# A change to a kernel

A Trainium2 kernel in Tile for eight cores. Each change is traced through the code before it is run; then its result is given, and at the end why.

## The inputs

From the reference program:

~~~python
D_MODEL = 1024
BATCH = 1
SEQ = 1024
DEPTH = 1
MEM_LEN = 256
HEAD_DIM = 64
N_DIFF_HEADS = 4
DIFF_V_DIM = 2 * HEAD_DIM
N_FOX_HEADS = 8
N_MEM_HEADS = 4
MEM_HEAD_DIM = D_MODEL // N_MEM_HEADS
D_FF = 4 * D_MODEL
N_BUCKETS = 32
MAX_DISTANCE = 128
Q_BLOCK = 128
EPS = 1e-6
DIFF_QK_W = N_DIFF_HEADS * 2 * HEAD_DIM
DIFF_V_W = N_DIFF_HEADS * DIFF_V_DIM
FOX_W = N_FOX_HEADS * HEAD_DIM
IN_SPLITS = [DIFF_QK_W, DIFF_QK_W, DIFF_V_W, FOX_W, FOX_W, FOX_W, N_FOX_HEADS, D_MODEL, D_MODEL]
IN_COLS = int(sum(IN_SPLITS))
IN_OFFSETS = [int(v) for v in np.cumsum(IN_SPLITS)[:-1]]
kernel_name = "hybrid_diff_fox_gated_block"
_drawn_inputs = setup_float32
def setup_float32(seed: int = 0) -> dict:
    key = jax.random.key(0)
    ks = jax.random.split(key, 24)
    n = lambda k, shape, s: jax.random.normal(k, shape, jnp.float32) * s
    gain = lambda k, shape: 1.0 + 0.02 * jax.random.normal(k, shape, jnp.float32)
    L = DEPTH
    return {
        "x": n(ks[0], (BATCH, SEQ, D_MODEL), 1.0),
        "mem": n(ks[1], (BATCH, MEM_LEN, D_MODEL), 1.0),
        "w_in": n(ks[2], (L, D_MODEL, IN_COLS), D_MODEL ** -0.5),
        "b_forget": 3.0 + n(ks[3], (L, N_FOX_HEADS), 1.0),
        "lambda_q1": n(ks[4], (L, HEAD_DIM), 0.1),
        "lambda_k1": n(ks[5], (L, HEAD_DIM), 0.1),
        "lambda_q2": n(ks[6], (L, HEAD_DIM), 0.1),
        "lambda_k2": n(ks[7], (L, HEAD_DIM), 0.1),
        "g_subln": gain(ks[8], (L, DIFF_V_DIM)),
        "rel_bias": n(ks[9], (N_BUCKETS, N_DIFF_HEADS), 0.5),
        "w_diff_out": n(ks[10], (L, DIFF_V_W, D_MODEL), DIFF_V_W ** -0.5),
        "w_fox_out": n(ks[11], (L, FOX_W, D_MODEL), FOX_W ** -0.5),
        "w_o": n(ks[12], (L, D_MODEL, D_MODEL), D_MODEL ** -0.5),
        "g_mix": gain(ks[13], (L, D_MODEL)),
        "g_mem_q": gain(ks[14], (L, D_MODEL)),
        "g_mem_kv": gain(ks[15], (L, D_MODEL)),
        "w_q_mem": n(ks[16], (L, D_MODEL, D_MODEL), D_MODEL ** -0.5),
        "w_kv_mem": n(ks[17], (L, D_MODEL, 2 * D_MODEL), D_MODEL ** -0.5),
        "w_o_mem": n(ks[18], (L, D_MODEL, D_MODEL), D_MODEL ** -0.5),
        "g_mlp": gain(ks[19], (L, D_MODEL)),
        "w1": n(ks[20], (L, D_MODEL, D_FF), D_MODEL ** -0.5),
        "w2": n(ks[21], (L, D_FF, D_MODEL), D_FF ** -0.5),
        "g_final": gain(ks[22], (D_MODEL,)),
    }
def setup_float32(seed=0):
    import zlib
    import numpy as np
    out = dict(_drawn_inputs(seed))
    spreads = {}
    factors = {'lambda_k1': 4.16,
     'lambda_q2': 4.423,
     'g_subln': 6.323,
     'g_mix': 3.188,
     'g_mem_q': 8.0,
     'g_mem_kv': 8.0,
     'g_mlp': 9.74,
     'g_final': 7.952}
    for name, (base, spread) in spreads.items():
        noise = np.random.default_rng([zlib.crc32(name.encode()), seed]).standard_normal(out[name].shape)
        drawn = base * np.exp(spread * noise) if base else spread * noise
        out[name] = __import__('jax').numpy.asarray(drawn.astype(out[name].dtype))
    for name, factor in factors.items():
        out[name] = (out[name] * factor).astype(out[name].dtype)
    return out
def setup_inputs():
    return {k: jnp.asarray(v).astype(jnp.bfloat16) for k, v in setup_float32(0).items()}
~~~

## The kernel

This version passes the check below. Parts that the changes do not touch are left out, as marked.

~~~python
import math
import numpy as np
import ml_dtypes
import concourse.bass as bass
import concourse.tile as tile
from concourse import mybir
from concourse.kernels.custom_comms.operand import DstId, remote_transfer
from concourse.libnrt import PhysicalAddress, get_dma_mask_from_physical, logical_to_physical_core_id
BF = mybir.dt.bfloat16
F32 = mybir.dt.float32
R32 = mybir.dt.float32r
F16 = mybir.dt.float16
AF = mybir.ActivationFunctionType
OP = mybir.AluOpType
AX = mybir.AxisListType
P = 128
D = 1024
NB = 8
EPS = 1e-6
BIG = 1e30
LAMBDA_INIT = 0.8 - 0.6
GROUPS = [list(range(8))]
ARMS = 256
def input_shard_spec():
    return {
        "rel_bias": (None, ("core_a", "core_b")),
        "b_forget": (None, ("core_a", "core_b", "hbm")),
    }
def _bf(a):
    return np.ascontiguousarray(a.astype(ml_dtypes.bfloat16))
def _buckets(dist):
    dist = np.maximum(dist, 0)
    d = np.maximum(dist, 1).astype(np.float32)
    large = 16 + (np.log(d / np.float32(16)) / np.float32(np.log(128 / 16)) * np.float32(16)).astype(np.int32)
    large = np.minimum(large, 31)
    return np.where(dist < 16, dist, large)
def _const_tables():
    eye = np.eye(P, dtype=np.float32)
    anti = eye[::-1].copy()
    k = np.arange(P)
    mask = np.where(k[None, :] >= k[:, None], 0.0, -BIG).astype(np.float32)
    half = np.zeros((P, 4, P), np.float32)
    half[:64, 0:2] = anti.reshape(2, 64, P).transpose(1, 0, 2)
# ... lines 44 to 50 left out
    cb = np.concatenate([eye, sel, half.reshape(P, -1)], axis=1)
    upper = np.where(k[:, None] <= k[None, :], 1.0, 0.0).astype(np.float32)
    cf = np.concatenate([8.0 * upper, np.full((P, P), 8.0, np.float32)], axis=1)
    n = np.arange(384) - 127
    oh = np.zeros((33, 384), np.float32)
    bk = _buckets(n)
    for i, (dd, b) in enumerate(zip(n, bk)):
        if dd < 0:
            oh[32, i] = -BIG
        else:
            oh[b, i] += 8.0
            oh[31, i] -= 8.0
    return _bf(cb), np.ascontiguousarray(cf), _bf(oh)
def kernel(tc, ins, outs):
# ... lines 65 to 70 left out
    gscr = nc.dram_tensor("gscr", [1, 384], BF, kind="Internal")
# ... lines 72 to 74 left out
    const = tc.alloc_tile_pool(name="const", bufs=1)
    wpool = tc.alloc_tile_pool(name="wpool", bufs=9)
    psum = tc.alloc_tile_pool(name="psum", bufs=1, space=bass.MemoryType.PSUM)
    turn = {"n": 0, "split": False}
    def bank(cols, dt, name, scores):
        if not turn["split"]:
            scores = turn["n"] % 4 != 3
            turn["n"] += 1
        return psum.tile([P, cols], dt, tag="s" if scores else "o", bufs=6 if scores else 2, name=name)
    def ps(name, scores=False):
        return bank(512, F32, name, scores)
    def psb(name, dt=F16):
        return bank(1024, dt, name, False)
    early = tc.alloc_tile_pool(name="early", bufs=1)
    gmx = const.tile([8, P], BF, name="gmx")
    nc.scalar.dma_start(out=gmx[:], in_=ins["g_mix"][0].rearrange("(k p) -> k p", p=P))
    ohs = const.tile([33, 384], BF, name="ohs")
    nc.scalar.dma_start(out=ohs[:], in_=oh_d[:, :])
    tabs = const.tile([33, 1], BF, name="tabs")
    nc.vector.memset(tabs[:], 1.0)
    nc.scalar.dma_start(out=tabs[0:32, :], in_=ins["rel_bias"][:, :])
    idt = const.tile([P, P + NB], BF, name="idt")
    nc.scalar.dma_start(out=idt[:], in_=cb_d[:, 0:P + NB])
    identb = idt[:, 0:P]
    xts = [early.tile([P, D], BF, tag="xt", bufs=5, name="xt") for b in range(NB)]
    def load_x(b):
        nc.sync.dma_start(out=xts[b][:], in_=x[b * P:(b + 1) * P, :])
    wb = early.tile([P, NB, 449], BF, tag="wbt", name="wb")
    def wcols(c0, c1, off):
        nc.sync.dma_start(out=wb[:, :, c0:c1], in_=w_in[:, off].rearrange("(k p) c -> p k c", p=P))
# ... lines 105 to 120 left out
    QT = early.tile([P, D], R32, name="QT")
    KT = early.tile([P, D], R32, name="KT")
    Vall = early.tile([P, NB, 3, 65], F16, name="Vall")
    zf = early.tile([P, NB], F32, name="zf")
    rx = early.tile([P, NB], F32, name="rx")
    sx = early.tile([P, NB], F32, name="sx")
    nc.vector.memset(Vall[:, :, :, 64:65], 1.0)
    rcs = early.tile([P, P], BF, name="rcs")
    nc.vector.memset(rcs[:], 0.0)
    cs = early.tile([P, P], BF, name="cs")
    nc.vector.memset(cs[:], 0.0)
    CT = early.tile([P, P], BF, name="CT")
    nmax = early.tile([P, 2, NB], F32, name="nmax")
    mpart = early.tile([P, 2, NB, 2], F32, name="mpart")
    logf = early.tile([P, NB], F32, name="logf")
    incl = early.tile([P, NB], F32, name="incl")
    ones8 = early.tile([P, NB], F32, name="ones8")
    nc.vector.memset(ones8[:], 1.0)
    osend = const.tile([P, NB, 192], F16, name="osend")
    orecv = const.tile([P, NB, 192], F16, name="orecv")
    xTs = [None, None]
    order = {}
    lo, hi = slice(0, 64), slice(64, 128)
    bfor = const.tile([P, 1], BF, name="bfor")
    nc.gpsimd.dma_start(out=bfor[:], in_=ins["b_forget"][0:1, :].broadcast_to((P, 1)))
    cb = const.tile([P, 4 * P], BF, name="cb")
    nc.sync.dma_start(out=cb[:], in_=cb_d[:, P + NB:5 * P + NB])
    cf = const.tile([P, 2 * P], F32, name="cf")
    nc.sync.dma_start(out=cf[:], in_=cf_d[:, :])
    gin = const.tile([25, P], BF, name="gin")
# ... lines 151 to 153 left out
    lqk = const.tile([P, 4, 64], BF, name="lqk")
    for i, nm in enumerate(("lambda_q1", "lambda_k1", "lambda_q2", "lambda_k2")):
        nc.gpsimd.dma_start(out=lqk[:, i, :], in_=ins[nm][0:1, :].broadcast_to((P, 64)))
    gfin = const.tile([P, D], BF, name="gfin")
    ident = const.tile([P, P], F16, name="ident")
# ... lines 159 to 161 left out
    sel = const.tile([P, NB, P], BF, name="sel")
    xown = const.tile([P, D], BF, name="xown")
    nc.sync.dma_start(out=xown[:], in_=x[bass.ds(pid * P, P), :])
    mts = []
    for b in range(2):
        mt = early.tile([P, D], BF, tag="xt", bufs=5, name="mt")
# ... lines 168 to 170 left out
    wkv = early.tile([P, NB, 256], BF, name="wkv")
# ... lines 172 to 175 left out
    def after(op, dep, why):
        tc.add_manual_dep(op.ins, dep.ins.name, mybir.DependencyInfo(mybir.DependencyClass.Sync, mybir.DependencyReason.DATA), reason=why)
        return op
    def behind(op, dep):
        tc.add_manual_dep(op.ins, dep.ins.name, mybir.DependencyInfo(mybir.DependencyClass.NoSync, mybir.DependencyReason.SCHED_ONLY), reason="order")
    def wload(t, src, r0, nk, c0, ncol):
        h = nk // 2
        for i in range(2):
            r = r0 + i * h * P
            d = nc.sync.dma_start(
                out=t[:, i * h:(i + 1) * h, :], in_=src[r:r + h * P, c0:c0 + ncol].rearrange("(k p) c -> p k c", p=P))
            if len(wdmas) == 8:
                after(d, order["p"], "the probabilities have their room")
            if len(wdmas) >= 3:
                tc.add_manual_dep(
                    d.ins, wdmas[-3].ins.name, mybir.DependencyInfo(mybir.DependencyClass.Sync, mybir.DependencyReason.DATA),
                    reason="few weight loads in flight")
            if wdmas:
                tc.add_manual_dep(
                    d.ins, wdmas[-1].ins.name, mybir.DependencyInfo(mybir.DependencyClass.NoSync, mybir.DependencyReason.SCHED_ONLY),
                    reason="weights in the order of use")
            if len(wdmas) == 21:
                after(d, order["osend"], "the exchange of the heads goes first")
            wdmas.append(d)
        return t
    def wchunk(src, r0, nk, c0, ncol, name, pool=None):
        if pool is None:
            t = wpool.tile([P, nk, ncol], BF, tag="w", name=name)
        else:
            t = pool.tile([P, nk, ncol], BF, tag="wl", bufs=3, name=name)
        return wload(t, src, r0, nk, c0, ncol)
# ... lines 207 to 209 left out
    def more_weights():
        big = early.tile([P, 2, NB, 512], BF, tag="big", bufs=2, name="wg23")
        wg.extend(wload(big[:, i], w_in, 0, 8, 3080 + 512 * (2 + i), 512) for i in range(2))
        wo.extend(wchunk(ins["w_o"][0], 512 * i, 4, 0, 1024, "wo") for i in range(2))
        wq.extend(wchunk(ins["w_q_mem"][0], 512 * i, 4, 0, 1024, "wq") for i in range(2))
    wo, wq, wom = [], [], []
    mm = nc.tensor.matmul
    nhalf = const.tile([P, 1], F32, name="nhalf")
    nc.gpsimd.memset(nhalf[:], -0.5)
    epst = const.tile([P, 1], F32, name="epst")
# ... lines 220 to 222 left out
    gcm = const.tile([P, 8], F32, name="gcm")
    nc.vector.tensor_scalar(gcm[:], gps[:, 0:8], 32.0, None, op0=OP.mult)
    g_mix = gcm[:]
    wv = early.tile([P, NB, 193], F16, name="wv")
    wqk = early.tile([P, NB, 256], R32, name="wqk")
    def gain(dst, c0, c1, eng):
        eng.tensor_tensor(dst, wb[:, :, c0:c1], g_mix.unsqueeze(2).broadcast_to((P, 8, c1 - c0)), op=OP.mult)
    def row_sumsq(src, ss):
        junk = early.tile([P, D], BF, tag="junk", bufs=1, name="junk")
        nc.scalar.activation(junk[:], src[:], AF.Square, accum_out=ss)
    def rstd_of(ss, rs, n):
        ms = early.tile([P, n], F32, tag="ms", bufs=3, name="ms")
        nc.vector.tensor_scalar(ms[:], ss, D * EPS, None, op0=OP.add)
        nc.gpsimd.tensor_tensor(rs, ms[:], nhalf[:].broadcast_to((P, n)), op=OP.pow)
    def rms_rows(src):
        ss = early.tile([P, 1], F32, tag="ss", bufs=3, name="ss")
        rs = early.tile([P, 1], F32, tag="rs", bufs=3, name="rs")
        row_sumsq(src, ss[:])
        nc.gpsimd.tensor_scalar(ss[:], ss[:], D * EPS, None, op0=OP.add)
        nc.gpsimd.tensor_tensor(rs[:], ss[:], nhalf[:], op=OP.pow)
        xn = early.tile([P, D], F16, tag="xn", bufs=3, name="xn")
        order["xn"] = nc.gpsimd.tensor_scalar(xn[:], src[:], rs[:], None, op0=OP.mult)
        return xn
    def transp8(src, name, dt=F16):
        t = psb(name, dt)
        for k in range(8):
            nc.tensor.transpose(t[:, k * P:(k + 1) * P], src[:, k * P:(k + 1) * P], identb if dt == BF else ident)
        return t
    def bcast(g):
        return g.unsqueeze(2).broadcast_to((P, 8, P))
    def split2(dst, src, shape, nm):
        nc.vector.tensor_copy(dst(0), src)
        nc.vector.tensor_tensor(dst(1), src, dst(0), op=OP.subtract)
    bf32 = early.tile([P, 1], F32, name="bf32")
    nc.vector.tensor_copy(bf32[:], bfor[:])
    def xT_block(b):
        hb = b // 4
        if b % 4 == 0:
            xTs[hb] = early.tile([P, NB, 512], R32, tag="big", bufs=2, name="xT")
        tp = transp8(xts[b], "tp", BF)
        dst = xTs[hb][:, :, (b % 4) * P:(b % 4 + 1) * P]
        src = tp[:].rearrange("p (k t) -> p k t", k=8)
        if b in (1, 4):
            nc.scalar.activation(dst, src, AF.Copy)
        else:
            nc.vector.tensor_copy(dst, src)
        row_sumsq(xts[b], sx[:, b:b + 1])
    v_acc = {}
    def v_mm(b):
        lc = slice((b % 4) * P, (b % 4 + 1) * P)
        v_acc[b] = acc = ps("v")
        n = 193 if b < 4 else 192
        for k in range(8):
            mm(acc[:, 0:n], lhsT=xTs[b // 4][:, k, lc].bitcast(BF)[:, 1::2], rhs=wv[:, k, 0:n], start=(k == 0), stop=(k == 7))
    def z_late():
        acc = ps("zl")
        for b in range(4):
            for k in range(8):
                mm(acc[:, b:b + 1], lhsT=xTs[1][:, k, b * P:(b + 1) * P].bitcast(BF)[:, 1::2], rhs=wv[:, k, 192:193], start=(k == 0), stop=(k == 7))
        zt = early.tile([P, 4], F32, name="zt")
        nc.vector.tensor_tensor(zt[:], acc[:, 0:4], rx[:, 4:8], op=OP.mult)
        nc.vector.tensor_scalar(zf[:, 4:8], zt[:], bf32[:], None, op0=OP.add)
    def v_evac(b):
        nc.scalar.activation(
            Vall[:, b, :, 0:64], v_acc[b][:, 0:192].rearrange("p (g d) -> p g d", g=3), AF.Copy, scale=rx[:, b:b + 1])
        if b < 4:
            nc.vector.tensor_scalar(zf[:, b:b + 1], v_acc[b][:, 192:193], rx[:, b:b + 1], bf32[:], op0=OP.mult, op1=OP.add)
    qk_acc = {}
    def qk_mm(hb, t):
        for w0 in ((128, 0)[t],):
            acc = ps("qk", scores=(hb == 1 and t == 1))
            qk_acc[hb, t] = acc
            for k in range(8):
                mm(acc[:], lhsT=wqk[:, k, w0:w0 + 128], rhs=xTs[hb][:, k, :], start=(k == 0), stop=(k == 7))
    rbc = early.tile([P, 2, 512], F32, name="rbc")
    def r_rows():
        split2(lambda j: rcs[:, 8 * j:8 * j + 8], rx[:], [8], "spr")
        rtp = ps("rtp")
        mm(rtp[:, 0:P], lhsT=rcs[:], rhs=identb, start=True, stop=True)
        RT = early.tile([P, P], BF, name="RT")
        order["RT"] = nc.vector.tensor_copy(RT[:], rtp[:, 0:P])
        return RT
    rbps = {}
    def r_bcast(RT, hb):
        rbps[hb] = rbp = ps("rbp")
        for b in range(4):
            mm(rbp[:, b * P:(b + 1) * P], lhsT=sel[0:64, 4 * hb + b, :], rhs=RT[0:64, :], start=True, stop=True)
        nc.scalar.activation(rbc[:, hb, :], rbp[:], AF.Copy)
    def qk_evac(hb):
        c = slice(512 * hb, 512 * hb + 512)
        for (dst, t) in ((KT, 0), (QT, 1)):
            order["qk"] = nc.vector.tensor_tensor(dst[:, c], qk_acc[hb, t][:], rbc[:, hb, :], op=OP.mult)
    def forget():
        za = early.tile([P, NB], F32, name="za")
        nc.scalar.activation(za[:], zf[:], AF.Abs)
        ze = early.tile([P, NB], F32, name="ze")
        nc.scalar.activation(ze[:], za[:], AF.Exp, scale=-1.0)
        zl = early.tile([P, NB], F32, name="zl")
        nc.scalar.activation(zl[:], ze[:], AF.Ln, bias=1.0)
        after(nc.vector.scalar_tensor_tensor(logf[:], zf[:], 0.0, zl[:], op0=OP.min, op1=OP.subtract), order["RT"], "no wait before it")
    def cumul_mm():
        cps = ps("cps")
        mm(cps[:, 0:8], lhsT=cf[:, 0:P], rhs=logf[:], start=True, stop=True)
        mm(cps[:, 8:16], lhsT=cf[:, P:2 * P], rhs=logf[:], start=True, stop=True)
        tot = early.tile([P, NB], F32, name="tot")
        after(nc.vector.tensor_copy(tot[:], cps[:, 8:16]), order["qk"], "behind the queries")
        nc.vector.tensor_tensor_scan(incl[:], ones8[:], tot[:], 0.0, op0=OP.mult, op1=OP.add)
        excl = early.tile([P, NB], F32, name="excl")
        nc.vector.tensor_tensor(excl[:], tot[:], incl[:], op=OP.subtract)
        c8 = early.tile([P, NB], F32, name="c8")
        nc.vector.tensor_tensor(c8[:], excl[:], cps[:, 0:8], op=OP.subtract)
        split2(lambda j: cs[:, 64 + 8 * j:64 + 8 * j + 8], c8[:], [8], "spc")
        c8r = early.tile([P, NB], F32, name="c8r")
        nc.vector.tensor_tensor(c8r[:], c8[:], cs[:, 64:72], op=OP.subtract)
        order["cs"] = nc.vector.tensor_tensor(cs[:, 80:88], c8r[:], cs[:, 72:80], op=OP.subtract)
    def cumul_T():
        ctp = ps("ctp")
        mm(ctp[:, 0:P], lhsT=cs[:], rhs=identb, start=True, stop=True)
        nc.scalar.activation(CT[:], ctp[:, 0:P], AF.Copy)
    sbank, ploc, tloc, slots = {}, {}, {}, {"n": 0}
    def scores(units):
        seqs, views = [], []
        for hd in "df":
            t = ps("s" + hd, scores=True)
            rows = lo if hd == "d" else hi
            ops, off = [], 0
            for i, part in units:
                qs = slice(i * P, (i + 1) * P)
                k0 = part * 512
                k1 = min((i + 1) * P, k0 + 512)
                w = k1 - k0
                o = off - k0
                ops.append((off, off + w, QT[rows, qs], KT[rows, k0:k1]))
                if hd == "d":
                    for kb, hc in ((i - 1, 128), (i, 0)):
                        if k0 <= kb * P < k1:
                            for h in range(2):
                                ops.append((o + kb * P, o + kb * P + P, hank[:, h, hc:hc + P], half[lo, h, :]))
                else:
                    if k1 == (i + 1) * P:
                        for h in range(2):
                            ops.append((off + w - P, off + w, half[hi, 2 + h, :], half[hi, h, :]))
                    for kb in range(k0 // P, k1 // P):
                        ops.append((o + kb * P, o + kb * P + P, sel[hi, kb, :], CT[hi, :]))
                views.append((i, part, hd, t[:, off:off + w]))
                sbank.setdefault((i, hd), []).append((t[:, off:off + w], k0, w))
                off += w
            seqs.append((t, ops))
        for n in range(max(len(ops) for _, ops in seqs)):
            for t, ops in seqs:
                if n < len(ops):
                    mm(t[:, ops[n][0]:ops[n][1]], lhsT=ops[n][2], rhs=ops[n][3], start=(n == 0), stop=(n == len(ops) - 1))
        for i, part, hd, v in views:
            u = "df".index(hd)
            nc.vector.tensor_reduce(mpart[:, u, i, part:part + 1], v, axis=AX.X, op=OP.max)
        if units[0][0] < 4:
            iu = slice(units[0][0], units[-1][0] + 1, 2)
            nc.vector.tensor_scalar(nmax[:, :, iu], mpart[:, :, iu, 0], -0.125, None, op0=OP.mult)
        for i, part, hd, v in views:
            u = "df".index(hd)
            if part == 1:
                nc.vector.tensor_scalar(
                    nmax[:, u, i:i + 1], mpart[:, u, i, 0:1], mpart[:, u, i, 1:2], -0.125, op0=OP.max, op1=OP.mult)
    def probs(blocks):
        for i in blocks:
            for u in range(2):
                slot, off = (2 * u + i // 2, 512 * (i % 2)) if i < 4 else (2 * (i % 2) + u, 0)
                ploc[i, "df"[u]] = slots["t"][:, slot, off:off + (i + 1) * P]
        for part in range(2):
            for i in blocks:
                for u in range(2):
                    for v, k0, w in sbank[i, "df"[u]][part:part + 1]:
                        order["p"] = nc.scalar.activation(ploc[i, "df"[u]][:, k0:k0 + w], v, AF.Exp, scale=0.125, bias=nmax[:, u, i:i + 1])
    def probs_T(blocks, hd, scalar=False):
        t = psb("pT")
        slot = 4 + slots["n"] % 4
        slots["n"] += 1
        dst = slots["t"][:, slot, :]
        n = 0
        for i in blocks:
            for h in hd:
                tloc[i, h] = dst[:, n * P:(n + i + 1) * P]
                for j in range(i + 1):
                    nc.tensor.transpose(t[:, n * P:(n + 1) * P], ploc[i, h][:, j * P:(j + 1) * P], ident)
                    n += 1
        if scalar:
            nc.scalar.activation(dst[:, 0:n * P], t[:, 0:n * P], AF.Copy)
        else:
            nc.vector.tensor_copy(dst[:, 0:n * P], t[:, 0:n * P])
    def pv(blocks):
        o = ps("o")
        nb = len(blocks)
        seq = []
        for n, i in enumerate(blocks):
            for j in range(i + 1):
                seq.append((195 * n, 195 * n + 130, tloc[i, "d"][:, j * P:(j + 1) * P], Vall[:, j, 0:2, :].rearrange("p a b -> p (a b)"), j == 0, j == i))
            for j in range(i + 1):
                seq.append((195 * n + 130, 195 * n + 195, tloc[i, "f"][:, j * P:(j + 1) * P], Vall[:, j, 2, :], j == 0, j == i))
        for c0, c1, l, r, a, b in seq:
            mm(o[:, c0:c1], lhsT=l, rhs=r, start=a, stop=b)
        o3 = o[:, 0:195 * nb].rearrange("p (g d) -> p g d", g=3 * nb)
        rc = early.tile([P, 6, 1], F32, tag="rc", bufs=2, name="rc")
        nc.vector.reciprocal(rc[:, 0:3 * nb], o3[:, :, 64:65])
        order["osend"] = nc.vector.tensor_tensor(
            osend[:, blocks[0]:blocks[0] + nb, :].rearrange("p n (g d) -> p (n g) d", g=3), o3[:, :, 0:64],
            rc[:, 0:3 * nb].broadcast_to((P, 3 * nb, 64)), op=OP.mult)
    with tc.manual_schedule(engines={mybir.EngineType.PE, mybir.EngineType.Activation}):
        xT_block(0)
        vps = ps("vps")
        mm(vps[0:1, 0:384], lhsT=tabs[:], rhs=ohs[:], start=True, stop=True)
        grow = const.tile([1, 384], BF, name="grow")
        nc.vector.tensor_copy(grow[:], vps[0:1, 0:384])
        nc.gpsimd.dma_start(out=gscr[:, :], in_=grow[:])
        nc.gpsimd.tensor_copy(sel[:], idt[:, P:P + NB].unsqueeze(2).broadcast_to((P, NB, P)))
        hank = const.tile([64, 2, 256], BF, name="hank")
# ... lines 438 to 449 left out
        gcol = const.tile([P, 25], F32, name="gcol")
        nc.vector.tensor_copy(gcol[:], gps[:, 0:25])
        gkv32 = const.tile([P, 8], F32, name="gkv32")
        nc.vector.tensor_scalar(gkv32[:], gcol[:, 8:16], 32.0, None, op0=OP.mult)
        g_mq, _, g_mlp = (gcol[:, 8 * i:8 * i + 8] for i in range(3))
        g_kv = gkv32[:]
        g_sub = gcol[:, 24:25]
        lpr = const.tile([P, 2, 64], F32, name="lpr")
        nc.vector.tensor_tensor(lpr[:], lqk[:, 0::2, :], lqk[:, 1::2, :], op=OP.mult)
        lsum = const.tile([P, 2], F32, name="lsum")
        nc.vector.tensor_reduce(lsum[:], lpr[:], axis=AX.X, op=OP.add)
        lex = const.tile([P, 2], F32, name="lex")
        nc.scalar.activation(lex[:], lsum[:], AF.Exp)
        nlam = const.tile([P, 1], F32, name="nlam")
        nc.vector.scalar_tensor_tensor(nlam[:], lex[:, 1:2], -LAMBDA_INIT, lex[:, 0:1], op0=OP.add, op1=OP.subtract)
        gsub8 = const.tile([P, 1], F32, name="gsub8")
        nc.vector.tensor_scalar(gsub8[:], g_sub, (1.0 - LAMBDA_INIT) * math.sqrt(128.0), None, op0=OP.mult)
        hTo = const.tile([P, NB, P], F16, name="hTo")
        xTo = const.tile([P, NB, P], BF, name="xTo")
# ... lines 469 to 488 left out
        RT = r_rows()
# ... lines 490 to 493 left out
        junk1 = early.tile([P, 1], F32, name="junk1")
# ... lines 495 to 497 left out
        r_bcast(RT, 1)
        tp = transp8(xown, "tpx", BF)
        after(nc.vector.tensor_copy(xTo[:], tp[:].rearrange("p (k t) -> p k t", k=8)), order["cs"], "behind the running sums")
        v_mm(5)
        v_evac(5)
        tph = transp8(xn_own, "tpo")
        v_mm(6)
        cumul_T()
        nc.scalar.activation(hTo[:], tph[:].rearrange("p (k t) -> p k t", k=8), AF.Copy)
        hgain = nc.gpsimd.tensor_tensor(hTo[:], hTo[:], bcast(g_mix), op=OP.mult)
        v_evac(6)
        turn["split"] = True
        slots["t"] = early.tile([P, 8, D], F16, tag="big", bufs=2, name="PP")
        scores([(0, 0), (2, 0)])
        scores([(1, 0)])
        scores([(3, 0)])
        xn_mem = [rms_rows(mts[b]) for b in range(2)]
        qk_mm(1, 0)
        probs([0, 2])
        more_weights()
        probs([1])
        probs([3])
        qk_mm(1, 1)
        qk_evac(1)
        v_mm(7)
        v_evac(7)
        sig = const.tile([P, 2, NB, P], F16, name="sig")
        def gate(n, fs=range(4), acc=None, scores=False):
            acc = acc or ps("gate", scores)
            for f in fs:
                for k in range(8):
                    mm(acc[:, f * P:(f + 1) * P], lhsT=wg[n][:, k, f * P:(f + 1) * P], rhs=hTo[:, k, :], start=(k == 0), stop=(k == 7))
            return acc
        def gate_evac(n, acc):
            gi, hf = n // 2, n % 2
            th = const.tile([P, 512], F32, tag="ge", bufs=1, name="ge")
            o = nc.scalar.activation(th[:], acc[:], AF.Tanh, scale=0.5)
            if n == 2:
                behind(o, order["yb"])
            o = nc.gpsimd.tensor_scalar(
                sig[:, gi, 4 * hf:4 * hf + 4, :].rearrange("p f t -> p (f t)"), th[:], 0.5, 0.5, op0=OP.mult, op1=OP.add)
            if n == 3:
                behind(o, order["pow"])
        memT = early.tile([P, NB, 256], F16, name="memT")
        wkg = early.tile([P, NB, 256], F16, tag="wbt", name="wkg")
        after(nc.gpsimd.tensor_tensor(wkg[:], wkv[:], g_kv.unsqueeze(2).broadcast_to((P, 8, 256)), op=OP.mult), order["xn"], "behind the short ones")
        xgp = const.tile([P, NB, P], F16, name="xgp")
        after(nc.gpsimd.tensor_tensor(xgp[:], xTo[:], bcast(g_mq), op=OP.mult), order["xn"], "behind the short ones")
        scores([(4, 0)])
        scores([(4, 1)])
        probs_T([0, 1], "df", True)
        probs_T([2], "df")
        probs_T([3], "df")
        scores([(5, 0)])
        pv([0, 1])
        pv([2, 3])
        probs([4])
        for i in range(5, 8):
            scores([(i, 1)])
            for hd in "df":
                probs_T([i - 1], hd, hd == "f")
            probs([i])
            if i < 7:
                scores([(i + 1, 0)])
            if i == 5:
                for b in range(2):
                    tp = transp8(xn_mem[b], "tpm")
                    if b:
                        nc.scalar.activation(memT[:, :, b * P:(b + 1) * P], tp[:].rearrange("p (k t) -> p k t", k=8), AF.Copy)
                    else:
                        nc.vector.tensor_copy(memT[:, :, b * P:(b + 1) * P], tp[:].rearrange("p (k t) -> p k t", k=8))
            if i == 6:
                kvmine = const.tile([P, 512], F16, name="kvmine")
                kvall = const.tile([P, 8, 512], F16, name="kvall")
                acc = ps("kacc")
                for k in range(8):
                    mm(acc[:, 0:256], lhsT=wkg[:, k, 0:128], rhs=memT[:, k, :], start=(k == 0), stop=(k == 7))
                nc.vector.tensor_copy(kvmine[:, 0:256], acc[:, 0:256])
                acc = ps("vacc")
                for b in range(2):
                    for k in range(8):
                        mm(acc[:, b * P:(b + 1) * P], lhsT=memT[:, k, b * P:(b + 1) * P], rhs=wkg[:, k, 128:256], start=(k == 0), stop=(k == 7))
                nc.vector.tensor_copy(kvmine[:, 256:512], acc[:, 0:256])
            if i == 7:
                g0 = gate(0, scores=True)
            pv([i - 1])
        for hd in "df":
            probs_T([7], hd, hd == "f")
        gate_evac(0, g0)
        g1 = gate(1, range(2), scores=True)
        pv([7])
        wom.extend(wchunk(ins["w_o_mem"][0], 512 * i, 4, 0, 1024, "wom") for i in range(2))
        after(nc.gpsimd.tensor_scalar(gfin[:], gfin[:], 32.0, None, op0=OP.mult), order["xn"], "behind the short ones")
        turn["split"] = False
        gate(1, range(2, 4), g1)
        gate_evac(1, g1)
        g2 = gate(2)
    with tc.collective(replica_groups=GROUPS, shared_outs=[kvall[:], orecv[:]], sems=2) as cc:
        inc = cc.remote_dma_broadcast_einops(kvall[:], kvmine[:], remote_sem=cc.sems[0], repeat="R p f -> S p R f")
        inc2 = cc.remote_dma_broadcast_einops(orecv[:], osend[:], remote_sem=cc.sems[1], rearrange="R p S f -> S p R f")
        cc.wait_inc(cc.sems[1], inc2, acquire=[orecv[:]])
        cc.wait_inc(cc.sems[0], inc, acquire=[kvall[:]])
    with tc.manual_schedule(engines={mybir.EngineType.PE, mybir.EngineType.Activation}):
        tp = psb("ybt")
        yb = const.tile([P, NB, 64], F16, name="yb")
        order["yb"] = nc.scalar.activation(yb[:], orecv[:, :, 128:192], AF.Copy)
        for k in range(4):
            nc.tensor.transpose(tp[:, k * P:(k + 1) * P], yb[:, 2 * k:2 * k + 2, :].rearrange("p a b -> p (a b)"), ident)
        g3 = gate(3)
        ybT = const.tile([P, 4, P], F16, name="ybT")
        nc.scalar.activation(ybT[:].rearrange("p k t -> p (k t)"), tp[:, 0:512], AF.Copy)
    early.release()
    late = tc.alloc_tile_pool(name="late", bufs=1, reuse_waits="tile")
    w1 = [wchunk(ins["w1"][0], 0, 8, 512 * i, 512, "w1", late if i in (1, 2, 3) else None) for i in range(8)]
    w2 = [wchunk(ins["w2"][0], 1024 * (i % 4), 8, 512 * (i // 4), 512, "w2", late if i in (5, 6, 7) else None) for i in range(8)]
    def rstd_late(dst, ss, d, n):
        ms = late.tile([P, n], F32, tag="msl", bufs=2, name="msl")
        nc.vector.tensor_scalar(ms[:], ss, d * EPS, None, op0=OP.add)
        order["pow"] = nc.gpsimd.tensor_tensor(dst, ms[:], nhalf[:].broadcast_to((P, n)), op=OP.pow)
    ones = late.tile([P, 1], BF, name="ones")
    nc.gpsimd.memset(ones[:], 1.0)
    near = late.tile([P, 3, D], BF, name="near")
    far = late.tile([P, 4, D], BF, name="far")
    yaT = late.tile([P, 4, P], F16, name="yaT")
    mT = late.tile([P, NB, P], F16, name="mT")
    def quarters(name):
        return [ps(name) for _ in range(4)]
    def proj(banks, w, rhs, kh, qs):
        for q in qs:
            for f in range(2):
                c = (2 * q + f) * P
                for k in range(4):
                    mm(banks[q][:, f * P:(f + 1) * P], lhsT=w[kh][:, k, c:c + P], rhs=rhs[:, 4 * kh + k, :],
                       start=(kh == 0 and f == 0 and k == 0), stop=(kh == 1 and f == 1 and k == 3))
    def resid(banks, prev, prevg, g, nm, dt):
        xT = late.tile([P, NB, P], F32, tag=nm + "x", name=nm + "x")
        xg = late.tile([P, NB, P], dt, tag="xg", name=nm + "g")
        xs = late.tile([P, NB, P], BF, tag="xs", name=nm + "s")
# ... lines 636 to 647 left out
    def sumsq(xs, nm):
        sp = ps(nm)
        for k in range(8):
            mm(sp[:, 0:1], lhsT=xs[:, k, :], rhs=ones[:], start=(k == 0), stop=(k == 7))
        return sp
    with tc.manual_schedule(engines={mybir.EngineType.PE, mybir.EngineType.Activation}):
        dd = late.tile([P, 4, P], F32, name="dd")
        nc.vector.scalar_tensor_tensor(dd[:], orecv[:, 1::2, 0:128], nlam[:], orecv[:, 0::2, 0:128], op0=OP.mult, op1=OP.add)
        sq = late.tile([P, 4, P], F32, name="sq")
        s4 = late.tile([P, 4], F32, name="s4")
        nc.vector.tensor_tensor(sq[:], dd[:], dd[:], op=OP.mult)
        nc.vector.tensor_reduce(s4[:], sq[:], axis=AX.X, op=OP.add)
        r4 = late.tile([P, 4], F32, name="r4")
# ... lines 661 to 663 left out
        ya = late.tile([P, 4, P], F16, name="ya")
        yaop = nc.vector.tensor_tensor(ya[:], dd[:], r4[:].unsqueeze(2).broadcast_to((P, 4, P)), op=OP.mult)
        def branch(acc, hf, fs):
            for f in fs:
                for k in range(4):
                    mm(acc[:, f * P:(f + 1) * P], lhsT=wfox[:, k, (4 * hf + f) * P:(4 * hf + f + 1) * P], rhs=ybT[:, k, :], start=(k == 0), stop=(k == 3))
        mbs = []
        def gated(acc, hf):
            mb = late.tile([P, 512], F32, tag="mb", bufs=2, name="mb")
            m = nc.vector.tensor_tensor(mb[:], acc[:], sig[:, 1, 4 * hf:4 * hf + 4, :].rearrange("p f t -> p (f t)"), op=OP.mult)
            behind(m, yaop)
            mbs.append(mb)
        bps = [ps("bps"), ps("bps")]
        branch(bps[0], 0, range(4))
        gated(bps[0], 0)
        branch(bps[1], 1, range(2))
        tp = psb("yat")
        for k in range(4):
            nc.tensor.transpose(tp[:, k * P:(k + 1) * P], ya[:, k, :], ident)
        nc.scalar.activation(yaT[:].rearrange("p k t -> p (k t)"), tp[:, 0:512], AF.Copy, scale=gsub8[:])
        branch(bps[1], 1, range(2, 4))
        gated(bps[1], 1)
        for q in range(4):
            aps = ps("aps")
            for f in range(2):
                for k in range(4):
                    mm(aps[:, f * P:(f + 1) * P], lhsT=wdif[:, k, (2 * q + f) * P:(2 * q + f + 1) * P], rhs=yaT[:, k, :], start=(k == 0), stop=(k == 3))
            ma = late.tile([P, 256], F32, tag="ma", bufs=2, name="ma")
            m = nc.vector.tensor_tensor(ma[:], aps[:, 0:256], sig[:, 0, 2 * q:2 * q + 2, :].rearrange("p f t -> p (f t)"), op=OP.mult)
# ... lines 693 to 697 left out
        for kh in range(2):
            proj(banks, wo, mT, kh, range(4))
        x1, x1g, x1s = resid(banks, xTo, xgp, g_mq, "x1", F16)
        rs1 = late.tile([P, 1], F32, name="rs1")
        nrs1 = late.tile([P, 1], F32, name="nrs1")
        def norm1():
            sp = sumsq(x1s, "ss1")
            rstd_late(rs1[:], sp[:, 0:1], D, 1)
        qT = late.tile([P, NB, P], F16, tag="qT", name="qT")
        pm = late.tile([P, 4, 256], F16, name="pm")
        mx4 = late.tile([P, 4], F32, name="mx4")
        nb4 = late.tile([P, 4], F32, name="nb4")
        sm4 = late.tile([P, 4], F32, name="sm4")
        rc4 = late.tile([P, 4], F32, name="rc4")
        pT = late.tile([P, 8, P], F16, name="pT")
        oT = late.tile([P, NB, P], F16, tag="mT", name="oT")
        qb = quarters("q_")
        def q_copy(q, engine):
            dst = qT[:, 2 * q:2 * q + 2, :].rearrange("p f t -> p (f t)")
            if engine is nc.vector:
                line(nc.vector.tensor_copy(dst, qb[q][:, 0:256]))
            else:
                nc.scalar.activation(dst, qb[q][:, 0:256], AF.Copy)
        def line(op):
            if "line" in order:
                behind(op, order["line"])
            order["line"] = op
        scs = [None, None]
        def logits(pr):
            scs[pr] = sc = ps("sc")
            for h in range(2):
                for kk in range(2):
                    f = 4 * pr + 2 * h + kk
                    mm(sc[:, h * 256:(h + 1) * 256], lhsT=qT[:, f, :], rhs=kvall[:, f, 0:256], start=(kk == 0), stop=(kk == 1))
        def row_max(pr):
            line(nc.vector.tensor_reduce(mx4[:, 2 * pr:2 * pr + 2], scs[pr][:].rearrange("p (h k) -> p h k", h=2), axis=AX.X, op=OP.max))
        def row_exp(pr):
            h2 = slice(2 * pr, 2 * pr + 2)
            line(nc.vector.tensor_scalar(nb4[:, h2], mx4[:, h2], nrs1[:], None, op0=OP.mult))
            for h in range(2):
                hd = 2 * pr + h
                nc.scalar.activation(
                    pm[:, hd, :], scs[pr][:, h * 256:(h + 1) * 256], AF.Exp, scale=rs1[:], bias=nb4[:, hd:hd + 1], accum_out=sm4[:, hd:hd + 1])
        def row_scale(hd):
            line(nc.vector.reciprocal(rc4[:, hd:hd + 1], sm4[:, hd:hd + 1]))
            line(nc.vector.tensor_scalar(pm[:, hd, :], pm[:, hd, :], rc4[:, hd:hd + 1], None, op0=OP.mult))
        def mem_T(pr):
            tp = psb("pt")
            for n in range(4):
                hd, kb = 2 * pr + n // 2, n % 2
                nc.tensor.transpose(tp[:, n * P:(n + 1) * P], pm[:, hd, kb * P:(kb + 1) * P], ident)
            line(nc.vector.tensor_copy(pT[:, 4 * pr:4 * pr + 4, :].rearrange("p n t -> p (n t)"), tp[:, 0:512]))
        def mem_out(pr):
            op = ps("op")
            for f4 in range(4):
                f = 4 * pr + f4
                hd = f // 2
                for kb in range(2):
                    mm(op[:, f4 * P:(f4 + 1) * P], lhsT=kvall[:, f, 256 + kb * P:256 + (kb + 1) * P], rhs=pT[:, 2 * hd + kb, :], start=(kb == 0), stop=(kb == 1))
            nc.scalar.activation(oT[:, 4 * pr:4 * pr + 4, :].rearrange("p f t -> p (f t)"), op[:], AF.Copy)
        proj(qb, wq, x1g, 0, (0, 1, 2))
        proj(qb, wq, x1g, 1, (0, 1))
# ... lines 760 to 764 left out
        row_max(0)
        line(nc.vector.tensor_scalar(rs1[:], rs1[:], 2.0, None, op0=OP.mult))
        line(nc.vector.tensor_scalar(nrs1[:], rs1[:], -1.0, None, op0=OP.mult))
        proj(qb, wq, x1g, 1, (2, 3))
        q_copy(2, nc.scalar)
# ... lines 770 to 781 left out
        x1gm = late.tile([P, NB, P], F32, name="x1gm")
# ... lines 783 to 790 left out
        aT = late.tile([P, 32, P], BF, name="aT")
        def up(c, acc, kh):
            for f in range(4):
                for k in range(4 * kh, 4 * kh + 4):
                    mm(acc[:, f * P:(f + 1) * P], lhsT=w1[c][:, k, f * P:(f + 1) * P], rhs=x2g[:, k, :],
                       start=(kh == 0 and f == 0 and k == 0), stop=(kh == 1 and f == 3 and k == 7))
        def relu2(c, acc):
            rl = late.tile([P, 512], BF, tag="rl", bufs=2, name="rl")
            nc.scalar.activation(rl[:], acc[:], AF.Relu)
            return nc.vector.tensor_tensor(aT[:, 4 * c:4 * c + 4, :].rearrange("p f t -> p (f t)"), rl[:], rl[:], op=OP.mult)
        us = [ps("u"), ps("u")]
        for kh in range(2):
            for c in range(2):
# ... lines 804 to 806 left out
        for c in range(2, 8):
            acc = ps("u")
            up(c, acc, 0)
            up(c, acc, 1)
            last = relu2(c, acc)
            if c < 4:
                ms = nc.gpsimd.memset((near, far)[c - 2][:], 0.0)
                tc.add_manual_dep(
# ... lines 815 to 817 left out
        ms2 = late.tile([P, 1], F32, name="ms2")
        nc.vector.tensor_scalar(ms2[:], sp2[:, 0:1], 1.0 / D, EPS, op0=OP.mult, op1=OP.add)
        rs2 = late.tile([P, 1], F32, name="rs2")
        nc.vector.reciprocal(rs2[:], ms2[:])
        x2b = late.tile([P, NB, P], BF, tag="qT", name="x2b")
        nc.vector.tensor_copy(x2b[:], x2[:])
        tp = psb("x2r", BF)
        for k in range(8):
            nc.tensor.transpose(tp[:, k * P:(k + 1) * P], x2b[:, k, :], identb)
        x2r = late.tile([P, D], BF, tag="sq", name="x2r")
        nc.vector.tensor_copy(x2r[:], tp[:])
        sqw = late.tile([P, 1], F32, name="sqw")
        nc.scalar.activation(sqw[:], epst[:], AF.Sqrt)
        yT = late.tile([P, NB, P], BF, tag="xg", name="yT")
        y = late.tile([P, D], F32, tag="x1x", name="y")
        yg = late.tile([P, D], F32, tag="x2x", name="yg")
        groups = ((4, 7), (7, 8))
        ssy = late.tile([P, 3], F32, name="ssy")
        sb = late.tile([P, 1], F32, name="sb")
        sy = late.tile([P, 1], F32, name="sy")
        ry = late.tile([P, 1], F32, name="ry")
        junk = late.tile([P, D], BF, tag="dd", name="junkl")
        mine = late.tile([P, D], BF, name="mine")
        def y_rows(t, c, acc, g):
            nc.vector.scalar_tensor_tensor(y[t, c], acc, rs2[t], x2r[t, c], op0=OP.mult, op1=OP.add)
            nc.scalar.activation(junk[t, c], y[t, c], AF.Square, accum_out=ssy[t, g:g + 1])
            nc.vector.tensor_tensor(yg[t, c], y[t, c], gfin[t, c], op=OP.mult)
        yp = ps("y")
        for k in range(32):
            mm(yp[:], lhsT=aT[:, k, :], rhs=w2[k // 8][:, k % 8, :], start=(k == 0), stop=(k == 31))
        y_rows(slice(0, P), slice(0, 512), yp[:], 0)
        def cols(h, g, ks=range(32), yp=None):
            f0, f1 = groups[g]
            t = slice(64 * h, 64 * h + 64)
            yp = yp or ps("y")
            for k in ks:
                for f in range(f0, f1):
                    mm(yp[:, (f - f0) * 64:(f - f0 + 1) * 64], lhsT=w2[4 + k // 8][:, k % 8, f % 4 * P:(f % 4 + 1) * P], rhs=aT[:, k, t],
                       start=(k == 0 and f == f0), stop=(k == 31 and f == f1 - 1))
            if ks[-1] == 31:
                nc.vector.tensor_copy(yT[:, f0:f1, t], yp[:, 0:64 * (f1 - f0)].rearrange("p (f t) -> p f t", f=f1 - f0))
            return yp
        def turned(h, g):
            f0, f1 = groups[g]
            t = slice(64 * h, 64 * h + 64)
            tp = psb("yt", BF)
            for f in range(f0, f1):
                nc.tensor.transpose(tp[0:64 * h + 64, (f - f0) * P:(f - f0 + 1) * P], yT[:, f, 0:64 * h + 64], identb)
            y_rows(t, slice(f0 * P, f1 * P), tp[t, 0:(f1 - f0) * P], g + 1)
            if g == 0:
                nc.vector.scalar_tensor_tensor(sb[t], ssy[t, 0:1], D * EPS, ssy[t, 1:2], op0=OP.add, op1=OP.add)
            else:
                nc.scalar.activation(sy[t], ssy[t, 2:3], AF.Sqrt, bias=sb[t])
                nc.vector.reciprocal(ry[t], sy[t])
                nc.vector.tensor_scalar(mine[t, 0:640], yg[t, 0:640], ry[t], None, op0=OP.mult)
                nc.scalar.activation(mine[t, 640:D], yg[t, 640:D], AF.Copy, scale=ry[t])
        a0 = cols(0, 0, range(24))
        a1 = cols(0, 1, range(24))
# ... lines 876 to 921 left out
~~~

## The check

Each version is built for the chip and then run in the instruction-level simulator with its race detector on. The run must end, and the outputs must be finite and agree with the reference within bounds. A version can fail by a data race, a semaphore race, a deadlock, NaN or inf, wrong values, a read of memory that it has not written, or a refusal by the build. The simulator fills memory that was never written with NaN and refuses most reads of bytes that still belong to an earlier tile. Tile gives a tile its slot at its first write; tiles of one tag take their slots in the order in which the code first writes them, while other ready work may be reordered; a deadlock over slots is found when the kernel is built.

## Change 1, to the kernel above

~~~diff
--- before.py
+++ after.py
@@ -340,10 +340,10 @@
         mm(ctp[:, 0:P], lhsT=cs[:], rhs=identb, start=True, stop=True)
         nc.scalar.activation(CT[:], ctp[:, 0:P], AF.Copy)
     sbank, ploc, tloc, slots = {}, {}, {}, {"n": 0}
-    def scores(units):
+    def scores(units, tiles=None):
         seqs, views = [], []
         for hd in "df":
-            t = ps("s" + hd, scores=True)
+            t = tiles["df".index(hd)] if tiles else ps("s" + hd, scores=True)
             rows = lo if hd == "d" else hi
             ops, off = [], 0
             for i, part in units:
@@ -380,7 +380,7 @@
             nc.vector.tensor_scalar(nmax[:, :, iu], mpart[:, :, iu, 0], -0.125, None, op0=OP.mult)
         for i, part, hd, v in views:
             u = "df".index(hd)
-            if part == 1:
+            if len(sbank[i, hd]) == 2:
                 nc.vector.tensor_scalar(
                     nmax[:, u, i:i + 1], mpart[:, u, i, 0:1], mpart[:, u, i, 1:2], -0.125, op0=OP.max, op1=OP.mult)
     def probs(blocks):
@@ -391,7 +391,7 @@
         for part in range(2):
             for i in blocks:
                 for u in range(2):
-                    for v, k0, w in sbank[i, "df"[u]][part:part + 1]:
+                    for v, k0, w in sorted(sbank[i, "df"[u]], key=lambda b: b[1])[part:part + 1]:
                         order["p"] = nc.scalar.activation(ploc[i, "df"[u]][:, k0:k0 + w], v, AF.Exp, scale=0.125, bias=nmax[:, u, i:i + 1])
     def probs_T(blocks, hd, scalar=False):
         t = psb("pT")
@@ -543,44 +543,50 @@
         after(nc.gpsimd.tensor_tensor(wkg[:], wkv[:], g_kv.unsqueeze(2).broadcast_to((P, 8, 256)), op=OP.mult), order["xn"], "behind the short ones")
         xgp = const.tile([P, NB, P], F16, name="xgp")
         after(nc.gpsimd.tensor_tensor(xgp[:], xTo[:], bcast(g_mq), op=OP.mult), order["xn"], "behind the short ones")
-        scores([(4, 0)])
-        scores([(4, 1)])
+        halves4 = [[ps("s" + hd, scores=True) for hd in "df"] for _ in range(3)]
+        scores([(4, 0)], halves4[0])
+        scores([(4, 1), (5, 1)], halves4[2])
+        scores([(5, 0)], halves4[1])
         probs_T([0, 1], "df", True)
         probs_T([2], "df")
         probs_T([3], "df")
-        scores([(5, 0)])
+        probs([4])
         pv([0, 1])
         pv([2, 3])
-        probs([4])
-        for i in range(5, 8):
-            scores([(i, 1)])
-            for hd in "df":
-                probs_T([i - 1], hd, hd == "f")
-            probs([i])
-            if i < 7:
-                scores([(i + 1, 0)])
-            if i == 5:
-                for b in range(2):
-                    tp = transp8(xn_mem[b], "tpm")
-                    if b:
-                        nc.scalar.activation(memT[:, :, b * P:(b + 1) * P], tp[:].rearrange("p (k t) -> p k t", k=8), AF.Copy)
-                    else:
-                        nc.vector.tensor_copy(memT[:, :, b * P:(b + 1) * P], tp[:].rearrange("p (k t) -> p k t", k=8))
-            if i == 6:
-                kvmine = const.tile([P, 512], F16, name="kvmine")
-                kvall = const.tile([P, 8, 512], F16, name="kvall")
-                acc = ps("kacc")
-                for k in range(8):
-                    mm(acc[:, 0:256], lhsT=wkg[:, k, 0:128], rhs=memT[:, k, :], start=(k == 0), stop=(k == 7))
-                nc.vector.tensor_copy(kvmine[:, 0:256], acc[:, 0:256])
-                acc = ps("vacc")
-                for b in range(2):
-                    for k in range(8):
-                        mm(acc[:, b * P:(b + 1) * P], lhsT=memT[:, k, b * P:(b + 1) * P], rhs=wkg[:, k, 128:256], start=(k == 0), stop=(k == 7))
-                nc.vector.tensor_copy(kvmine[:, 256:512], acc[:, 0:256])
-            if i == 7:
-                g0 = gate(0, scores=True)
-            pv([i - 1])
+        probs([5])
+        scores([(6, 0)])
+        probs_T([4], "d")
+        probs_T([4], "f", True)
+        pv([4])
+        scores([(6, 1)])
+        for b in range(2):
+            tp = transp8(xn_mem[b], "tpm")
+            if b:
+                nc.scalar.activation(memT[:, :, b * P:(b + 1) * P], tp[:].rearrange("p (k t) -> p k t", k=8), AF.Copy)
+            else:
+                nc.vector.tensor_copy(memT[:, :, b * P:(b + 1) * P], tp[:].rearrange("p (k t) -> p k t", k=8))
+        probs([6])
+        scores([(7, 0)])
+        probs_T([5], "d")
+        probs_T([5], "f", True)
+        pv([5])
+        scores([(7, 1)])
+        probs([7])
+        kvmine = const.tile([P, 512], F16, name="kvmine")
+        kvall = const.tile([P, 8, 512], F16, name="kvall")
+        acc = ps("kacc")
+        for k in range(8):
+            mm(acc[:, 0:256], lhsT=wkg[:, k, 0:128], rhs=memT[:, k, :], start=(k == 0), stop=(k == 7))
+        nc.vector.tensor_copy(kvmine[:, 0:256], acc[:, 0:256])
+        acc = ps("vacc")
+        for b in range(2):
+            for k in range(8):
+                mm(acc[:, b * P:(b + 1) * P], lhsT=memT[:, k, b * P:(b + 1) * P], rhs=wkg[:, k, 128:256], start=(k == 0), stop=(k == 7))
+        nc.vector.tensor_copy(kvmine[:, 256:512], acc[:, 0:256])
+        probs_T([6], "d")
+        probs_T([6], "f", True)
+        pv([6])
+        g0 = gate(0, scores=True)
         for hd in "df":
             probs_T([7], hd, hd == "f")
         gate_evac(0, g0)
~~~

### Trace

1. The diff, hunk by hunk.
   - `scores(units, tiles=None)`: takes either given tiles or fresh `ps("s" + hd, scores=True)`; tag "s", 6 buffers.
   - `nmax` condition: `part == 1` becomes `len(sbank[i, hd]) == 2`.
   - `probs`: the list of pieces is sorted by `k0` before `[part:part + 1]`.
   - Main sequence: `halves4` holds three pairs of "s" tiles, filled in the order 0, 2, 1; (4,1) and (5,1) share a pair. The loop over 5..7 is unrolled and reordered; `memT`, `kvmine` and `gate(0)` move. Touched: tags "s" and "o", the eight slots of `PP`, `mpart`, `nmax`, `tloc`.

2. Do the shared tiles hold (4,1) and (5,1) without overlap? For (4,1): k0=512, k1=min(640,1024)=640, w=128, off=0, o=-512. For (5,1): k1=768, w=256, off=128, o=-384. Together they use 384 of 512 fp32 columns. Block 4 in unit 5 lands at -384+512=128 and block 5 at 256. The diagonal term of "f" goes to off+w-P = 256..384, which is block 5. For "d", unit 4 has kb=3 (384, outside the part) and kb=4 at column 0; unit 5 has kb=4 and 5. All columns agree.

3. Does one `start` for the bank suffice for two units? `start=(n == 0)` is only on the first matmul. The PSUM page of the Trainium skill states that a first matmul clears the bits of the whole 2 KiB bank on the written quadrants, and that a later one overwrites where the bit is clear. Unit 5's first operation is `QT ... KT` over columns 128..384, its full width, so it overwrites; its bias matmuls then add. Outputs span all 128 partitions. "d" and "f" use different row halves, and each has its own tile, so different row tiles do not share a bank.

4. Is `nmax` written once both parts exist? Trips:
   - (4,0): `sbank[4]` has length 1, nothing is written.
   - (4,1),(5,1): `sbank[4]` has length 2, and `mpart[:, u, 4, 0:1]` was reduced in the previous call; `nmax` 4 is written. `sbank[5]` has length 1 and is skipped, so the unwritten `mpart[:, u, 5, 0]` is not read.
   - (5,0): length 2, `nmax` 5 uses part 1 from before and part 0 reduced just above.
   - (6,0) length 1, (6,1) length 2; 7 likewise.
   - Blocks 0..3 have length 1 and use the `units[0][0] < 4` line.
   With the old condition block 5 would have read unwritten bytes; the new one is what makes the order legal.

5. Does `probs([5])` pair pieces with the right columns? `sbank[5]` is appended as k0=512, then k0=0. Sorting gives 0, then 512. Writes go to `ploc[...][:, 0:512]` and `[:, 512:768]`, and `ploc` for block 5 has 768 columns. The key is an integer, so no access patterns are compared.

6. `PP` slots 0..3. Blocks 0..3 fill slots 0 to 3; block 4 uses 0 and 1, block 5 uses 2 and 3, block 6 uses 0 and 1, block 7 uses 2 and 3. Could an overwrite precede a read in program order? `probs_T([0,1])`, `[2]` and `[3]` all stand before `probs([4])` and `probs([5])`. `probs_T([4], ...)` stands before `probs([6])`, and `probs_T([5], ...)` before `probs([7])`. `probs_T([6], ...)` comes after `probs([7])`, which writes slots 2 and 3 while block 6 is in 0 and 1. Each overwrite follows its read, and the tracked write-after-read orders PE against ACT.

7. `PP` slots 4..7, `4 + n % 4`: [0,1] takes 4, [2] 5, [3] 6, 4d 7, 4f 4, 5d 5, 5f 6, 6d 7, 6f 4, 7d 5, 7f 6. `pv([0, 1])` reads 4 before 4f rewrites it; `pv([2, 3])` reads 5 and 6 before 5d and 5f; `pv([4])` reads 7 and 4 before 6d and 6f; `pv([5])` reads 5 and 6 before 7d and 7f. No index is reused while live.

8. Slots of tag "s". Before the hunk seven tiles are written: three score pairs and `qk_mm(1, 1)`. Their last readers are `probs([0, 2])`, `probs([1])`, `probs([3])` and `qk_evac(1)`, all earlier in code, so the three new pairs fill six slots. Does the order 0, 2, 1 against the call order matter? A slot goes to a tile at its first write, so the call order claims nothing. After that:
   - (6,0) needs pair 0, freed by `probs([4])`.
   - (6,1) and (7,0) need pairs 2 and 1, freed by `probs([5])`, which reads both (5,1) and (5,0).
   - (7,1) needs the pair of (6,0), freed by `probs([6])`.
   - `g0` and `g1` need slots freed by `probs([6])` or `probs([7])`.
   Each freeing ACT line stands before the PE line that needs it.

9. Can PE and ACT, both in code order, block each other? ACT: copy of T[0,1], `probs([4])`, `probs([5])`, copy of 4f, copy of `memT` for b=1, `probs([6])`, copy of 5f, `probs([7])`, copy of 6f, copy of 7f. PE: scores of 4 and 5, T[0,1], T[2], T[3], `pv` twice, (6,0), T4, pv4, (6,1), `tpm`, (7,0), T5, pv5, (7,1), `kacc`, `vacc`, T6, pv6, `g0`, T7.
   - T[3] needs one of two "o" slots, freed by the copy of T[0,1], the first ACT item.
   - `probs([4])` waits for (4,1)'s maximum and for T[0..3], all earlier on PE.
   - pv5 waits for the copy of 5f, behind `probs([6])`, whose scores are earlier on PE.
   - (7,1) waits for `probs([6])` only.
   Every wait points to an earlier line of the other list, so no cycle can form.

10. Tag "o", two slots: T4d, T4f and pv4 need three tiles in turn. T4d is released by a VectorE copy, T4f by ACT, `pv` by the VectorE multiply into `osend`. VectorE is not under the manual order, and each of these copies depends on PE work already issued, the ACT one also on the ACT items before it. `kacc` and `vacc` are released by copies into `kvmine`.

11. Bank sharing between ACT and VectorE: `probs([4])` reads (4,1) in the bank where VectorE reduces (5,1). The PSUM page names two reading engines in one bank and quadrant as a collision. Both are accesses to the same tile, and the same-bank tracking serialises engine pairs within a tensor. Moreover, `nmax` of block 4 is written after both reduces in code, and the existing (0,0),(2,0) pair has this shape too.

12. Moved work. `memT` is written by two copies before `kacc` reads it; `wkg` and `xn_mem` are produced above the hunk. `kvmine` and `kvall` are still created before the collective, and both halves of `kvmine` are written. `order["p"]` is used at the ninth weight load, inside `more_weights`, above the hunk (the head of the weight list is left out). `order["osend"]` is still from `pv([7])` when `wom` is loaded. `g0` is created before `gate_evac(0, g0)`. Operands are of kinds already used, and no GpSimd instruction gains a PSUM operand.

13. Weighing. No definite fault remains. The riskiest access is block 5 with part 1 before part 0: its maximum closes with `len(sbank[i, hd]) == 2` and its columns with the sort by `k0`. The residual risk is in slot order for `halves4`, which first-write allocation covers. The forecast is a pass.

Verdict before the run: it passes the check (chance of passing: 90 in 100).

### Result

The version passed the check.

## Why change 1 passed

A near version read memory that it had not written, or went out of bounds:

~~~text
concourse.bass_interp.WorkerFailure: Worker process crashed during simulation: 1 (exit code 1), 2 (exit code 1), 3 (exit code 1), 4 (exit code 1), 5 (exit code 1), 6 (exit code 1), 7 (exit code 1), 8 (exit code 1)
Worker 1 raised RuntimeError: Attempt to read data for sbuf tensor mpart_154 (id: 29) accessed memory that's uninitialized
(The other workers' errors are in this exception's `raised`, and on stderr.)
~~~

From that version to this one:

~~~diff
--- before.py
+++ after.py
@@ -381,5 +381,5 @@
         for i, part, hd, v in views:
             u = "df".index(hd)
-            if part == 1:
+            if len(sbank[i, hd]) == 2:
                 nc.vector.tensor_scalar(
                     nmax[:, u, i:i + 1], mpart[:, u, i, 0:1], mpart[:, u, i, 1:2], -0.125, op0=OP.max, op1=OP.mult)
@@ -392,5 +392,5 @@
             for i in blocks:
                 for u in range(2):
-                    for v, k0, w in sbank[i, "df"[u]][part:part + 1]:
+                    for v, k0, w in sorted(sbank[i, "df"[u]], key=lambda b: b[1])[part:part + 1]:
                         order["p"] = nc.scalar.activation(ploc[i, "df"[u]][:, k0:k0 + w], v, AF.Exp, scale=0.125, bias=nmax[:, u, i:i + 1])
     def probs_T(blocks, hd, scalar=False):
~~~

The place most easily broken is block 5, whose second half is now scored first: `scores([(4, 1), (5, 1)], halves4[2])` stands before `scores([(5, 0)], halves4[1])`. For block 5 the first call reduces into `mpart[:, u, 5, 1]` only; `mpart[:, u, 5, 0]` is written by the second. The combined maximum reads both.

`if len(sbank[i, hd]) == 2:` keeps this right. `sbank[5, hd]` has length 1 after the first call and 2 after the second, so `nmax` for block 5 is formed when both partial maxima exist. Block 4 reaches length 2 already in the shared call, after its own (4,0).

The near version had `if part == 1:` there. For unit (5, 1) that reads `mpart[:, u, i, 0:1]` with i = 5 before any write, and its message names `mpart_154` as uninitialized. The rule comes from the message: the simulator refuses a VectorE instruction's read of SBUF memory never written. The message gives only the tensor; in the printed code block 5's part 0 is the one element of `mpart` that this version reads before its write. The other line that differs, the sort in `probs`, does not touch `mpart`: each piece carries its own `k0`, so the sort only sets the order of the two exponentials.

The kernel before the change kept `if part == 1:` safely, because every block's part 0 was scored before its part 1. What the near version would do on a chip is not run.

The trace in hindsight. The forecast was right. Step 4 decided it: it followed the length of `sbank` through each call and said that "With the old condition block 5 would have read unwritten bytes", which the near version's message for `mpart_154` bears out. Two statements are false, though neither changes the forecast. Step 13 says that block 5's columns close with the sort by `k0`, but the columns come from the `k0` stored with each piece and would be right unsorted. Step 8 says that seven tiles of tag "s" are written before the hunk, but seven is the count since `turn["split"] = True`; before that line `turn["n"] % 4 != 3` already gave three tiles in four to that tag. Step 12 rested in part on left-out lines for the number of weight loads before `more_weights`, and said so. The pass settles, for the simulator, the doubts about first-write order in `halves4` and about a cycle between PE and ACT; steps 8 and 9 had closed both from the code.

To carry over. When a change computes the pieces of a split reduction in a new order, check that the combining step is triggered by all pieces being present, not by the index of the piece that used to come last.
